# A change to a kernel

A Trainium2 kernel in raw Bass. Each change is traced through the code before it is run; then its result is given, and at the end why.

## The inputs

From the reference program:

~~~python
D_MODEL = 1024
BATCH = 1
SEQ = 256
DEPTH = 2
GRID_W = 64
CTX_LEN = 256
EPS = 1e-6
F_FLOOR = 1e-20
N_MOD = 6
HG_WIDTH = 512
HG_HEADS = 4
HG_DIM = HG_WIDTH // HG_HEADS
CHUNK = 16
SC_WIDTH = 512
SC_HALF = SC_WIDTH // 2
CONV_W = 3
IN_COLS = 5 * HG_WIDTH + 3 * SC_WIDTH
SPLITS = tuple(HG_WIDTH * i for i in range(1, 6)) + (5 * HG_WIDTH + SC_WIDTH, 5 * HG_WIDTH + 2 * SC_WIDTH)
PEER_HEADS = 8
PEER_QDIM = 256
PEER_HALF = PEER_QDIM // 2
N_KEYS = 128
N_EXPERTS = N_KEYS * N_KEYS
PEER_TOPK = 16
PEER_BLOCK = 128
N_MIXERS = 3
N_LAYERS_A = (DEPTH + 2) // N_MIXERS
N_LAYERS_B = (DEPTH + 1) // N_MIXERS
N_LAYERS_C = DEPTH // N_MIXERS
HEAD_DIM = 64
N_HEADS = D_MODEL // (2 * HEAD_DIM)
V_HEAD_DIM = 2 * HEAD_DIM
Q_BLOCK = 128
ROPE_THETA = 10000.0
D_FF = 4 * D_MODEL
HYENA_EMB_DIM = 33
HYENA_FILTER_ORDER = 64
HYENA_SHORT_WIDTH = 3
HYENA_DECAY_TARGET = 1e-2
HYENA_FAST_DECAY_PCT = 0.3
HYENA_SLOW_DECAY_PCT = 1.5
CONV_WIDTH = 31
NORM_EPS = 1e-6
LN_EPS = 1e-5
def setup_inputs(seed=0):
    out = dict(first_inputs(seed))
    for name, value in second_inputs(seed + 1).items():
        if name != "x":
            out[name + "_2"] = value
    return out
def setup_inputs(seed=0):
    import zlib
    import numpy as np
    out = dict(_drawn_inputs(seed))
    spreads = {}
    factors = {'ctx': 15.378,
     'c_ctx': 6.63,
     'norm_mlp_post_2': 2.872,
     'attn_lambda_2': 8.0,
     'attn_subln_2': 21.499,
     'hy_b_in_2': 4.31,
     'hy_b_short_2': 5.367,
     'hy_filt_freq_2': 3.697,
     'hy_b_out_2': 64.0,
     'norm_mix_pre_2': 2.779,
     'norm_mix_post_2': 2.839}
    for name, (base, spread) in spreads.items():
        noise = np.random.default_rng([zlib.crc32(name.encode()), seed]).standard_normal(out[name].shape)
        drawn = base * np.exp(spread * noise) if base else spread * noise
        out[name] = jnp.asarray(drawn.astype(out[name].dtype))
    for name, factor in factors.items():
        out[name] = (out[name] * factor).astype(out[name].dtype)
    return out
~~~

## The kernel

This version passes the check below. Parts that the changes do not touch are left out, as marked.

~~~python
from contextlib import ExitStack
import itertools
import numpy as np
import concourse.bass as bass
from concourse import mybir
from concourse.alu_op_type import AluOpType as ALU
ACT = mybir.ActivationFunctionType
AX = mybir.AxisListType.X
F32 = mybir.dt.float32
F32R = mybir.dt.float32r
U32 = mybir.dt.uint32
U8 = mybir.dt.uint8
P = 128
# ... lines 14 to 22 left out
PH, PK, TOPK = 8, 128, 16
NSEL = PH * TOPK
NEXP = PK * PK
# ... lines 26 to 46 left out
        self.split, self.m0 = split, m0
        self.count = count
def program(nc, A, out):
    ctx = ExitStack()
    place_of = {}
    def sb(name, shape, dt=F32):
        place_of[name] = -(-nc.sbuf_base // 32) * 32
        return ctx.enter_context(nc.sbuf_tensor(name, shape, dt))
    def rounded(name, shape, where, skip=0):
        return nc.alloc_sbuf_tensor_at(name, shape, F32R, offset=place_of[where] + 4 * skip)
    def sem(name):
        return ctx.enter_context(nc.semaphore(name))
    with ctx:
        ring = sb("ring", [P, 2, KT, CW])
        xs = sb("xs", [P, NT, D])
        cs = sb("cs", [P, NT, D])
        hA, hB = sb("hA", [P, NT, D]), sb("hB", [P, NT, D])
        hT = sb("hT", [P, KT, T])
        vec = sb("vec", [P, 3, D])
        GAIN, SCALE, SHIFT = range(3)
        GATE = SCALE
        pgate = sb("pgate", [P, D])
        mod_io = sb("mod_io", [P, 2, CW])
        ident = sb("ident", [P, P])
        mean_mat = sb("mean_mat", [P, P])
        masks = sb("masks", [P, 14, P], U8)
        iota16 = sb("iota16", [P, TOPK])
        states = sb("states", [P, 2, HEADS, P])
        lb = sb("lb", [P, 2, 2, HEADS])
        oml = sb("oml", [P, 2, 2, HEADS])
        convc = sb("convc", [P, 2, HEADS, 3])
        condS = sb("condS", [P, KT, 4])
        stat = sb("stat", [P, 16])
        eps = sb("eps", [P, 1])
        ARENA = 27776
        arena = sb("arena", [P, ARENA])
        W_HI = 2 * (FF // P) * T + NT * D
        hT_hi, hT_lo = rounded("hT_hi", [P, KT, T], "hT"), rounded("hT_lo", [P, KT, T], "hB")
        w_lo = rounded("w_lo", [P, 2, KT, CW], "ring")
        w_hi = rounded("w_hi", [P, 2, KT, CW], "arena", W_HI)
        hid_hi = rounded("hid_hi", [P, FF // P, T], "arena")
# ... lines 88 to 94 stand in the diff
                self.at = 0
            def take(self, *dims):
                n = int(np.prod(dims))
                flat = arena[:, self.at:self.at + n]
                self.at += n
                assert self.at <= ARENA, self.at
                if len(dims) == 1:
                    return flat
                names = "abcd"[:len(dims)]
                return flat.rearrange(f"p ({' '.join(names)}) -> p {' '.join(names)}",
                                      **{k: v for k, v in zip(names, dims)})
        ring_full = [sem(f"ring_full{s}") for s in range(2)]
        QUARTERS = 4
        part_full = [[sem(f"part_full{s}{q}") for q in range(QUARTERS)] for s in range(2)]
        high_done = sem("high_done")
        low_done = sem("low_done")
        tr_low = sem("tr_low")
        sq_done = sem("sq_done")
        hid_high = sem("hid_high")
        ring_done = sem("ring_done")
        bank_free = sem("bank_free")
        first_in = sem("first_in")
        consts_in = sem("consts_in")
        cond_ready = sem("cond_ready")
        bias_in = [sem(f"bias_in{s}") for s in range(2)]
        mod_stored = [sem(f"mod_stored{s}") for s in range(2)]
        masks_in = sem("masks_in")
        vec_full = sem("vec_full")
        vec_used = sem("vec_used")
        normed = sem("normed")
        tr_done = sem("tr_done")
        tr_out = sem("tr_out")
        lev_ready = sem("lev_ready")
        lev_mm = sem("lev_mm")
        scan_ready = sem("scan_ready")
        o_done = sem("o_done")
        o_sq = sem("o_sq")
        o_ms = sem("o_ms")
        o_root = sem("o_root")
        kr_turned = sem("kr_turned")
        kr_out = sem("kr_out")
# ... lines 136 to 142 left out
        gate_sub = sem("gate_sub")
        gate_exp = sem("gate_exp")
        picks = sem("picks")
# ... lines 146 to 156 left out
        held_out = sem("held_out")
        held_in = sem("held_in")
# ... lines 159 to 194 left out
        dve_step, act_step, pool_step = sem("dve_step"), sem("act_step"), sem("pool_step")
# ... lines 196 to 250 left out
        def mod(l, who, j):
            return mods[l, who, j * D:(j + 1) * D]
        def pre(l, who, g, j):
            return [(GAIN, g), (SHIFT, mod(l, who, j)), (SCALE, mod(l, who, j + 1))]
        X, C = 0, 1
        rows = {}
        rows["n_c0"] = pre(0, C, A["norm1_g"][0], 0)
        rows["r_c0"] = [(GATE, mod(0, C, 2))]
        rows["p_c0"] = pre(0, C, A["norm2_g"][0], 3)
        rows["n_x0"] = pre(0, X, A["norm1_g"][0], 0)
        rows["r_x0"] = [(GATE, mod(0, X, 2))]
        rows["p_x0"] = pre(0, X, A["norm2_g"][0], 3)
        rows["n_x1"] = pre(1, X, A["norm1_g"][1], 0)
        rows["n_c1"] = pre(1, C, A["norm1_g"][1], 0)
        rows["r_x1"] = [(GATE, mod(1, X, 2))]
        rows["p_x1"] = pre(1, X, A["norm2_g"][1], 3)
        rows["n_kv"] = pre(2, C, A["norm_mix_pre"][0], 0)
        rows["final"] = [(GAIN, A["final_g"])]
        rows["n_q"] = pre(2, X, A["norm_mix_pre"][0], 0)
        rows["o_0"] = [(GAIN, A["norm_mix_post"][0]), (GATE, mod(2, X, 2))]
        rows["n_m0"] = pre(2, X, A["norm_mlp_pre"][0], 3)
        rows["m_0"] = [(GAIN, A["norm_mlp_post"][0]), (GATE, mod(2, X, 5))]
        rows["n_h"] = pre(3, X, A["norm_mix_pre"][1], 0)
        rows["o_1"] = [(GAIN, A["norm_mix_post"][1]), (GATE, mod(3, X, 2)), (SHIFT, A["hy_b_out"])]
        rows["n_m1"] = pre(3, X, A["norm_mlp_pre"][1], 3)
        rows["m_1"] = [(GAIN, A["norm_mlp_post"][1]), (GATE, mod(3, X, 5))]
        stage_no, rows_in, total = {}, {}, 0
        for j, (name, rs) in enumerate(rows.items()):
            stage_no[name] = j
            total += 16 * len(rs)
            rows_in[name] = total
        norm_order = [s for s in rows if s[0] in "np" and s != "final"]
        norm_buf = {s: hB if s in ("n_x0", "p_x0", "n_x1", "n_kv") else hA for s in norm_order}
        norm_no = {s: j for j, s in enumerate(norm_order)}
        turn_no = {s: j for j, s in enumerate(
            ["n_c0", "p_c0", "n_x0", "p_x0", "n_x1", "n_c1", "p_x1", "n_kv", "kc", "n_q", "q", "kx", "ao",
             "n_m0", "n_h", "vv", "n_m1"])}
        parts_of = {"n_c0": L_in[0], "n_c1": L_in[2], "n_q": L_qkv,
                    "n_m0": L_up[0], "n_h": L_hin, "n_m1": L_up[1]}
        low_no = {s: j for j, s in enumerate(parts_of)}
        resid_no = {s: j for j, s in enumerate(
# ... lines 292 to 298 stand in the diff
        SELS = [(w, t, n, j) for j, (w, t, lo, hi) in enumerate(SEGS) for n in range(lo, hi)]
        SEG_END = list(itertools.accumulate(hi - lo for _, _, lo, hi in SEGS))
        PAIRS = [n // 2 for n in SEG_END]
        FIRST_PAIRS, ALL_PAIRS = PAIRS[4], PAIRS[6]
        def on_pe(j):
# ... lines 304 to 321 stand in the diff
            PICK_SLOTS[k] = [FIRST_PAIRS + 13 + 5 * j + i for i in range(5)]
        class Times:
            def __init__(self, norm, turn, base):
                self.norm, self.turn = norm, turn
                r = base + 4
                self.chunk = [[base, base, base + 1, base + 1], [base + 2, base + 2, base + 3, base + 3],
                              [r, r, r + 1, r + 1], [r + 1, r + 2, r + 2, r + 3]]
                self.chunk += [[r + 4 + 4 * c + b for b in range(4)] for c in range(4)]
                self.evict = [c[-1] + 1 for c in self.chunk]
# ... lines 331 to 343 stand in the diff
        SF, KF, SB, KB, Q, QF, QB, G, CG, BG = [a.take(HEADS, T) for _ in range(10)]
        HV = Q
        OSQ, ORS = SF, SB
        att = a.take(NT, HEADS, T)
        ivN = a.take(NT, HW)
        mixT = hT
        KRN = arena[:, 8 * 1024:10 * 1024].rearrange("p (d s h k) -> p d s h k", d=2, s=NT, h=HEADS)
        assert a.at <= MAIN
        a = Area()
        qrT = a.take(2 * PH, T)
        subk = a.take(2 * PH, PK)
        sc = a.take(2 * PH, PK)
        sc2 = [sc, qrT.rearrange("p j t -> p (j t)")[:, 0:2 * PH * PK].rearrange("p (j k) -> p j k", k=PK)]
        eqs2 = [b.rearrange("p j k -> p (j k)").rearrange("p (n a) -> p n a", a=TOPK) for b in sc2]
        cand = a.take(PH, TOPK, TOPK)
        vals = a.take(PH, 2, TOPK)
        vidx = a.take(PH, 2, TOPK).bitcast(U32)
        vidx_f = a.take(PH, 2, TOPK)
        top = a.take(PH, TOPK)
        pos = a.take(PH, TOPK).bitcast(U32)
        pos2 = a.take(2, NSEL).bitcast(U32)
        pos_f = a.take(2, NSEL)
        sel = a.take(2, NSEL)
        eidx_f = a.take(NSEL)
        zsum = a.take(PH)
        assert a.at <= MAIN
        a = Area()
        a.at = MAIN
        gates = a.take(2, NT, NSEL)
        eidx = a.take(2, NT, NSEL).bitcast(U32)
        uv = a.take(SLOTS, 2 * D)
        assert a.at >= W_HI + 2 * KT * CW
        ivN1 = uv[:, 0, 0:NT * HW].rearrange("p (t v) -> p t v", t=NT)
        assert MAIN + 2 * 2 * NT * NSEL // 2 + NT * HW <= W_HI
        acc = a.take(D)
        dots = a.take(4)
        coef = a.take(4)
        a = Area()
        kcN = a.take(NT, D)
        vN = a.take(2 * NT, D)
        kT = a.take(AH, 2 * T)
        assert a.at <= MAIN
# ... lines 386 to 394 left out
        assert a.at <= W_HI
        a.at = W_HI
# ... lines 397 to 401 left out
        a.at = 2 * (FF // P) * T
# ... lines 403 to 409 left out
        assert a.at >= 2 * (FF // P) * T
        idft = a.take(2, NT, T)
        assert a.at <= W_HI
        a.at = W_HI
        Vf = a.take(2, NT, D)
        vNat = a.take(NT, D)
        a.at = W_HI + 2 * KT * CW
# ... lines 417 to 426 left out
        f_spec = arena[:, a.at:a.at + 4 * D].rearrange("p (c d) -> p c d", c=2)
# ... lines 428 to 431 left out
        assert a.at <= MAIN
# ... lines 433 to 466 left out
        def weave(first, last, segment, *streams):
            due = [next(x, None) for x in streams]
            for g in range(first, last + 1):
                segment(g, first, last)
                for n, x in enumerate(streams):
                    while due[n] is not None and due[n] <= g:
                        due[n] = next(x, None)
            assert due == [None] * len(streams), due
# ... lines 475 to 478 left out
        def _(sp):
# ... lines 480 to 544 left out
            sp.wait_ge(picks, pick_no[0, 1, 3] + 1)
# ... lines 546 to 577 left out
        def _(pe):
# ... lines 579 to 684 left out
            def modulation(l):
                L = L_mod[l]
                for c in range(L.n):
                    o = ps[0:2, 2 * ((L.e0 + c) % 2), :]
                    for half in range(2):
                        yield MOD_AT[l] + 2 * c + half
# ... lines 691 to 713 left out
            def make_states(k, iv):
                for d, src in enumerate((KF, KB)):
# ... lines 716 to 781 left out
            def front_pieces(m):
                L, times, n = L_in[m], TIMES[m], {1: 1, 3: 2}[m]
# ... lines 784 to 800 left out
            def level_pieces(m):
                times, base = TIMES[m], {1: 9, 3: 25}[m]
# ... lines 803 to 833 left out
            def back_pieces(m):
                at = TIMES[m].tail
                yield at
                pe.wait_ge(scan_ready, 2)
                attend(m, range(2))
                yield at + 1
                attend(m, range(2, HEADS)).then_inc(o_done, 1)
                yield at + 3
                pe.wait_ge(bank_free, L_in[m].e0 + 7 + 3)
                mean_square(1, 2 * ((L_in[m].e0 + 7) % 2))
                yield OUT
                pe.wait_ge(mix_ready, 2)
                yield from out_pieces(L_out[m], OUT)
# ... lines 847 to 865 left out
            def peer_pieces(p, first):
                for c in range(first, 4):
                    for b in range(4):
                        yield WQ[p][c][b]
                        query(p, c, b)
                        if b == 2 and c > first:
                            yield WQ[p][c - 1][3] + 2
                            score(p, c - 1)
                yield WQ[p][3][3] + 2
                score(p, 3)
                yield WQ[p][3][3] + 3
                pe.wait_ge(score_out, 8 * p + 8)
# ... lines 878 to 892 left out
            def segment(g, first, last):
# ... lines 894 to 957 left out
            def filters():
                yield FILTERS + 1
                pe.wait_ge(filt_in, 16 * N_FILTER_TABS)
                for j in range(3):
                    if j:
                        yield FILTERS + 1 + 3 * j
# ... lines 964 to 967 left out
                for t in range(NT):
                    yield FILTERS + 10 + t
# ... lines 970 to 977 left out
                for part in range(2):
                    for ft in range(NT):
                        yield FILTERS + 14 + 2 * part + ft
# ... lines 981 to 990 left out
                yield FILTERS + 18
                pe.wait_ge(k_out, 2)
            def early_mods():
                yield 6
                modulation0(10, 11)
                yield 7
                modulation0(11, 12)
# ... lines 998 to 1004 left out
            weave(0, FIRST_PAIRS, segment,
                  itertools.chain(peer_pieces(0, 1), early_mods(), turn_norm_pieces("n_x0", TIMES[1].turn), front_pieces(1)),
                  level_pieces(1),
                  itertools.chain(back_pieces(1), turn_norm_pieces("p_x0", POST + 3), peer_pieces(1, 0),
                                  modulation(1), modulation(2), filters(),
                                  turn_norm_pieces("n_x1", TIMES[3].turn), front_pieces(3)), level_pieces(3))
# ... lines 1011 to 1033 left out
            weave(FIRST_PAIRS, ALL_PAIRS, segment,
                  itertools.chain(peer_pieces(2, 1), modulation(3), turn_norm_pieces("n_kv", KV + 3), kv_pieces()))
# ... lines 1036 to 1076 left out
        def _(act):
# ... lines 1078 to 1146 left out
            def modulation(l):
                for c in range(12):
                    yield MOD_AT[l] + 2 * c + 2
# ... lines 1150 to 1161 left out
                act.activation(s.rearrange("p h t -> p (h t)"), pair(L.e0 + c), ACT.Sigmoid)
                act.activation(k.rearrange("p h t -> p (h t)"), pair(L.e0 + c), ACT.Sigmoid,
                               scale=-1.0).then_inc(bank_free, 1)
                after(L, c)
            def take_chunk(L, c):
                if c == 2:
                    copy_features(L, 2, Q)
                elif c == 3:
                    copy_tokens(L, 3, ivN)
                else:
                    dst, func = {4: (CG, ACT.Copy), 5: (HV, ACT.Copy), 6: (BG, ACT.Copy), 7: (G, ACT.Silu)}[c]
                    copy_features(L, c, dst, func)
                after(L, c)
            def square_out(n):
                act.wait_ge(o_done, n + 1)
                act.activation(OSQ.rearrange("p h t -> p (h t)"), ps[:, 4:6, :].rearrange("p a b -> p (a b)"),
                               ACT.Square).then_inc(o_sq, 1)
            def root_out(n, bank):
                act.wait_ge(o_ms, n + 1)
                act.activation(ORS.rearrange("p h t -> p (h t)"), ps[:, bank:bank + 2, :].rearrange("p a b -> p (a b)"),
                               ACT.Sqrt, bias=eps[:, 0:1]).then_inc(o_root, 1)
            def take_states(k):
                act.wait_ge(kr_turned, k + 1)
                act.activation(KRN.rearrange("p d s h k -> p (d s) (h k)"), ps[:, 4:8, :], ACT.Copy).then_inc(kr_out, 1)
                act.wait_ge(st_done, k + 1)
                act.activation(states[:, :, :, :].rearrange("p d h v -> p d (h v)"), ps[:, 4:6, :],
                               ACT.Copy).then_inc(st_out, 1)
            def mixer0():
                L = L_in[0]
                for c in range(2):
                    forget(L, c)
                for c in range(2, 8):
                    take_chunk(L, c)
                modulation0(8, 9)
                square_out(0)
                root_out(0, 6)
                modulation0(9, 10)
                take_states(0)
            def front_pieces(m):
                L, times = L_in[m], TIMES[m]
# ... lines 1202 to 1208 stand in the diff
                    yield times.evict[c]
                    if c < 2:
                        forget(L, c)
                    else:
                        take_chunk(L, c)
            def back_pieces(m):
                at = TIMES[m].tail
                yield at + 2
                square_out(1)
                yield at + 4
                root_out(1, 2 * ((L_in[m].e0 + 7) % 2))
            def query_out(p, c):
                copy_features(L_wq[p], c, qrT[:, 4 * c:4 * c + 4, :])
            def take_score(p, c):
                for t in range(NT):
                    act.wait_ge(score_mm, 8 * p + 2 * c + t + 1)
                    act.activation(sc2[t][:, 4 * c:4 * c + 4, :].rearrange("p j k -> p (j k)"), ps[:, 4 + t, :],
                                   ACT.Copy).then_inc(score_out, 1)
            def peer_pieces(p, first):
                for c in range(first, 4):
                    yield WQ[p][c][3] + 1
                    if c > first:
                        take_score(p, c - 1)
                    query_out(p, c)
                yield WQ[p][3][3] + 3
# ... lines 1234 to 1240 stand in the diff
            def pick_exp(k):
                h = slice(k[2] * HQ, (k[2] + 1) * HQ)
                act.wait_ge(gate_sub, pick_no[k] + 1)
                act.activation(top[:, h, :], top[:, h, :], ACT.Exp).then_inc(gate_exp, 1)
            def pick_pieces(keys):
                for k in keys:
# ... lines 1247 to 1255 stand in the diff
                    act.wait_ge(dot_done, 2 * (g + 1))
                    act.activation(coef[:, c], dots[:, c], ACT.Gelu).then_inc(gelu_done, 1)
            def kv_pieces():
                for c, dst in enumerate((kcN[:, :, 0:CW], kcN[:, :, CW:D], vN[:, 0:NT, 0:CW], vN[:, 0:NT, CW:D])):
                    yield KV + 5 + 4 * c + 4
                    if c == 0:
                        act.wait_ge(picks, len(PICK_ORDER))
                    copy_tokens(L_kv, c, dst)
                yield from turn_pieces("kc", kT[:, :, 0:T], KV + 23)
            def filter_pieces():
                for j in range(3):
                    yield FILTERS + 1 + 3 * j
                    if j == 0:
                        act.wait_ge(f_arg, 1)
                    act.wait_ge(f_mm, j + 1)
                    act.activation(f_x[0:ORDER, :], ps[0:ORDER, 0, 0:T], ACT.Identity, scale=f_b[0:ORDER, 3:4],
                                   bias=f_b[0:ORDER, 4 + j:5 + j]).then_inc(f_lin, 1)
                    yield FILTERS + 3 + 3 * j
                    act.wait_ge(f_red, j + 1)
                    act.activation(f_hid[0:ORDER, :], f_x[0:ORDER, :], ACT.Sin).then_inc(f_sin, 1)
                for part in range(2):
                    yield FILTERS + 15 + 2 * part
                    act.wait_ge(k_mm, part + 1)
                    act.activation(f_spec[:, part], ps[:, 0:4, :].rearrange("p a b -> p (a b)"), ACT.Copy).then_inc(k_out, 1)
                    act.wait_ge(k_out, part + 1)
                    act.dma_start(spectra[part].rearrange("(t p) d -> p t d", p=P),
                                  f_spec[:, part].rearrange("p (t d) -> p t d", t=NT)).then_inc(spec_out, 16)
            def attention():
                for j in range(NT * AH):
                    b, par = 4 + 2 * (j % 2), j % 2
                    act.wait_ge(s_bias, j + 1)
                    if j >= 2:
                        act.wait_ge(a_turned, j - 1)
                    for half in range(2):
                        act.activation(prob[:, par, half, :], ps[:, b + half, :], ACT.Exp, scale=AD ** -0.5,
                                       bias=a_small[:, par, half:half + 1],
                                       accum_out=a_small[:, par, 2 + half:3 + half]).then_inc(s_exp, 1)
                    if j >= 1:
                        attention_out(j - 1)
                attention_out(NT * AH - 1)
# ... lines 1296 to 1305 left out
                               accum_out=ao_ms[:, j:j + 1]).then_inc(ao_sq, 1)
            def mlp(i):
                stream = [(L, c) for L in (L_up[i], L_down[i]) for c in range(8)]
                turn_norm(f"n_m{i}")
                L = L_up[i]
                for c in range(8):
                    n = 8 * i + c
                    sq = hid_sq[:, c % 2, :]
                    chunk_there(L, c)
                    if c >= 2:
                        act.wait_ge(hid, n - 1)
                    act.activation(sq, pair(L.e0 + c), ACT.Relu).then_inc(bank_free, 1)
                    act.wait_ge(bank_free, L.e0 + c + 3)
                    act.activation(sq, sq, ACT.Square).then_inc(sq_done, 1)
                    act.wait_ge(sq_done, n + 1)
                    act.activation(hid_hi[:, 4 * c:4 * c + 4, :].rearrange("p b t -> p (b t)"), sq, ACT.Copy).then_inc(hid_high, 1)
                    split_high(*stream[c + 2])
                L = L_down[i]
                for c in range(2, 8):
                    split_high(L, c)
                    if c in (5, 7):
                        b = 0 if c == 5 else 1
                        act.wait_ge(ring_done, L.g0 + 4 * b + 3 + 3)
                        e = L.e0 + b
                        act.activation(yM[:, :, b * CW:(b + 1) * CW], ps[:, 2 * (e % 2):2 * (e % 2) + 2, :],
                                       ACT.Copy).then_inc(bank_free, 1)
                root(2)
            act.wait_ge(lam_sums, 1)
            act.activation(lb[:, :, :, :], lb[:, :, :, :], ACT.Exp).then_inc(lam_exps, 1)
            def early_mods():
                for c in range(10, 12):
                    yield c - 1
                    modulation0(c, c + 1)
            modulation0(0, 4)
            root(0)
            modulation0(4, 6)
            split_high(L_in[0], 0)
            modulation0(6, 8)
            turn("n_c0", hT_hi)
            split_high(L_in[0], 1)
            mixer0()
# ... lines 1347 to 1357 stand in the diff
            turn_parts("n_c1")
            L = L_in[2]
            forget(L, 0)
            forget(L, 1)
            copy_tokens(L, 2, ivN1)
            take_states(1)
            square_out(2)
            root_out(2, 6)
            turn_norm("p_x1")
            peer_start(2)
            pick_exp((2, 0, 0))
            weave(FIRST_PAIRS, ALL_PAIRS, segment, peer_pieces(2, 1), gate_piece(3, FIRST_PAIRS), pick_pieces(PICK_ORDER[17:]), modulation(3),
                  norm_pieces("n_kv", KV), kv_pieces())
            root(0)
            wall_at(act, 0)
            turn_norm("n_q")
            for c, dst in enumerate((qN[:, :, 0:CW], qN[:, :, CW:D], kxN[:, :, 0:CW], kxN[:, :, CW:D],
                                     vN[:, NT:, 0:CW], vN[:, NT:, CW:D])):
                copy_tokens(L_qkv, c, dst)
                after(L_qkv, c)
            act.wait_ge(lam_sums, 2)
            act.activation(stat[:, 8:10], stat[:, 8:10], ACT.Exp).then_inc(lam_exps, 1)
            turn("q", qT)
            turn("kx", kT[:, :, T:2 * T])
            attention()
            turn("ao", hT)
            for c in range(2):
                copy_tokens(L_ao, c, yA[:, :, c * CW:(c + 1) * CW])
            root(2)
            wall_at(act, 1)
            mlp(0)
            wall_at(act, 2)
            act.wait_ge(tab_in, 16 * (N_ATT_TABS + N_HY_TABS))
            def spectrum(dst, n):
                for part in range(2):
                    act.wait_ge(k_mm, 2 * n + part + 1)
                    act.activation(dst[:, part].rearrange("p t (c d) -> p (t c) d", c=2), ps[:, 4:8, :],
                                   ACT.Copy).then_inc(k_out, 1)
            turn_norm("n_h")
            for c in range(6):
# ... lines 1398 to 1415 left out
        def _(dve):
# ... lines 1417 to 1480 left out
            def modulation(l):
                for c in range(12):
                    yield MOD_AT[l] + 2 * c + 2
# ... lines 1484 to 1552 left out
            def scan_update(l, queries, last):
# ... lines 1554 to 1564 left out
                for j, (b, f) in enumerate(todo):
# ... lines 1566 to 1676 left out
            def front_pieces(m):
                times, base, conv = TIMES[m], {1: 9, 3: 25}[m], {1: mixT[:, 4:8, :], 3: HV}[m]
# ... lines 1679 to 1694 left out
                        if d == 0:
                            ins.then_inc(lev_ready, 1)
                        else:
                            st.do(ins)
                            scan_update(lev, True, lambda ins: ins.then_inc(lev_ready, 1))
                        dve.wait_ge(lev_ready, base + i + 2)
                yield times.tail
                conv_centre(m, conv)
                yield times.tail + 1
                conv_sides(m, conv)
                yield times.tail + 2
                conv_gate(conv)
            def back_pieces(m):
                yield TIMES[m].tail + 5
                weigh_out(m, 1)
                for c in range(2):
                    yield OUT + 2 * c + 2
                    gated_chunk("r_x0", L_out[m], c, hB)
                residual("r_x0", L_out[m], xs, hB)
            def top16(values, index, source, rows_):
                for j in rows_:
                    st.do(dve.max(values(j)[:, 0:8], source(j)))
                st.settle()
                for j in rows_:
                    st.do(dve.max_index(index(j)[:, 0:8], values(j)[:, 0:8], source(j)))
                st.settle()
                for j in rows_:
                    st.do(dve.match_replace(source(j), values(j)[:, 0:8], source(j), NEG))
                st.settle()
                for j in rows_:
                    st.do(dve.max(values(j)[:, 8:16], source(j)))
                st.settle()
                for j in rows_:
                    st.do(dve.max_index(index(j)[:, 8:16], values(j)[:, 8:16], source(j)))
                st.settle()
            def pick(k, slots=None):
                p, t, q = k
                l, par, no = p // 2, p % 2, pick_no[k]
                sc, eqs = sc2[t], eqs2[t]
                slots = iter(slots or [0] * 5)
# ... lines 1735 to 1741 stand in the diff
                top16(lambda j: vals[:, j // 2, j % 2, :], lambda j: vidx[:, j // 2, j % 2, :],
                      lambda j: sc[:, j, :], range(2 * q * HQ, 2 * (q + 1) * HQ))
                yield next(slots)
                st.do(dve.tensor_copy(vidx_f[:, h], vidx[:, h]))
                st.do(dve.tensor_tensor(cand[:, h], vals[:, h, 0, :].unsqueeze(3).to_broadcast([P, HQ, TOPK, TOPK]),
                                        vals[:, h, 1, :].unsqueeze(2).to_broadcast([P, HQ, TOPK, TOPK]), ALU.add))
                st.settle()
                candr = cand.rearrange("p h a b -> p h (a b)")
                top16(lambda j: top[:, j, :], lambda j: pos[:, j, :], lambda j: candr[:, j, :], range(q * HQ, (q + 1) * HQ))
                yield next(slots)
                z = zsum[:, h].unsqueeze(2).to_broadcast([P, HQ, TOPK])
                st.do(dve.tensor_copy(zsum[:, h], top[:, h, 0]))
                st.settle()
                dve.tensor_tensor(top[:, h], top[:, h], z, ALU.subtract).then_inc(gate_sub, 1)
                posr = pos.rearrange("p h k -> p (h k)")[:, r]
                st.do(dve.tensor_scalar(pos2[:, 0, r], posr, 4, None, ALU.logical_shift_right))
                st.do(dve.tensor_scalar(pos2[:, 1, r], posr, TOPK - 1, None, ALU.bitwise_and))
                st.settle()
                st.do(dve.tensor_copy(pos_f[:, :, r], pos2[:, :, r]))
                st.settle()
                eq = eqs[:, r, :]
                eq4 = eq.rearrange("p (h k) a -> p h k a", h=HQ)
                for half in range(2):
                    st.do(dve.tensor_tensor(eq, pos_f[:, half, r].unsqueeze(2).to_broadcast([P, NQ, TOPK]),
                                            iota16[:, :].unsqueeze(1).to_broadcast([P, NQ, TOPK]), ALU.is_equal))
                    st.settle()
                    st.do(dve.tensor_tensor(eq4, eq4, vidx_f[:, h, half, :].unsqueeze(2).to_broadcast([P, HQ, TOPK, TOPK]),
                                            ALU.mult))
                    st.settle()
                    st.do(dve.reduce_sum(sel[:, half, r], eq, AX))
                    st.settle()
                    yield next(slots)
                st.do(dve.tensor_scalar(eidx_f[:, r], sel[:, 0, r], float(PK), float(l * NEXP), ALU.mult, ALU.add))
                st.settle()
                st.do(dve.tensor_tensor(eidx_f[:, r], eidx_f[:, r], sel[:, 1, r], ALU.add))
                st.settle()
                st.do(dve.tensor_copy(eidx[:, par, t, r], eidx_f[:, r]))
                dve.wait_ge(gate_exp, no + 1)
                st.do(dve.reduce_sum(zsum[:, h], top[:, h], AX))
                st.settle()
                st.do(dve.reciprocal(zsum[:, h], zsum[:, h]))
                st.settle()
                dve.tensor_tensor(gates[:, par, t, r].rearrange("p (h k) -> p h k", h=HQ), top[:, h], z, ALU.mult).then_inc(picks, 1)
                dve.wait_ge(picks, no + 1)
            def pick_pieces(keys):
                for k in keys:
                    yield from pick(k, PICK_SLOTS[k])
            def filter_pieces():
                yield FILTERS
# ... lines 1791 to 1795 left out
                for j in range(3):
                    yield FILTERS + 2 + 3 * j
# ... lines 1798 to 1807 left out
                for t in range(NT):
                    yield FILTERS + 10 + t
# ... lines 1810 to 1817 left out
                yield FILTERS + 12
# ... lines 1819 to 1823 left out
                yield FILTERS + 13
# ... lines 1825 to 1856 left out
            def flush(seg):
                p, t, lo, hi = SEGS[seg]
# ... lines 1859 to 1867 left out
                    dve.wait_ge(dve_added, dve_upto[SEG_END[seg]])
                    dve.tensor_tensor(acc, acc, sums, ALU.add).then_inc(sums_taken, 1)
                    dve.wait_ge(sums_taken, seg + 1)
                    st.do(dve.tensor_tensor(acc, acc, pgate[:, :], ALU.mult))
                    st.settle()
                else:
                    dve.tensor_tensor(acc, sums, pgate[:, :], ALU.mult).then_inc(sums_taken, 1)
                    dve.wait_ge(sums_taken, seg + 1)
                dst = peer_dst[p][:, t, :]
                dve.tensor_tensor(dst, dst, acc, ALU.add).then_inc(peer_out, 1)
                dve.wait_ge(peer_out, seg + 1)
            def segment(g, first, last):
                done = (2 * g - 2, 2 * g - 1) if g > first else ()
                for s in range(2):
                    if g < last:
                        dot(2 * g + s)
                    if s == 0:
                        for j in done:
                            weigh(j)
                    if done and not on_pe(done[s]):
                        add_row(done[s])
                if done and 2 * g in SEG_END:
                    flush(SEG_END.index(2 * g))
            def early_mods():
                for c in range(10, 12):
                    yield c - 1
                    modulation0(c, c + 1)
            def context_pieces():
                yield KV
                dve.wait_ge(ctx2_in, 16)
                yield from norm_pieces("n_kv", cs, KV)
            modulation0(0, 4)
            dve.wait_ge(consts_in, 16 * N_CONSTS)
            squares(cs, 0, hA)
            modulation0(4, 6)
            inverse(0)
            norm_scale("n_c0", cs)
            norm_shift("n_c0")
            modulation0(6, 8)
            turn_parts("n_c0")
# ... lines 1908 to 1917 stand in the diff
            L = L_in[2]
            for d in range(2):
                forget(2, d)
            for lev in range(LEVELS):
                if lev < LEVELS - 1:
                    scan_update(lev, False, st.do)
                    st.settle()
                else:
                    scan_update(lev, False, lambda ins: ins.then_inc(scan_ready, 1))
            weigh_out(3, 2)
            gated("r_x1", L_out[3], xs, hA)
            norm("p_x1", xs)
            run(pick((2, 0, 0)))
            weave(FIRST_PAIRS, ALL_PAIRS, segment, pick_pieces(PICK_ORDER[17:]), modulation(3), context_pieces())
            rms(xs, 0, hA)
            dve.wait_ge(vec_full, rows_in["final"])
            for t in range(NT):
                ins = dve.scalar_tensor_tensor(xs[:, t, :], xs[:, t, :], stat[:, t:t + 1], vec[:, GAIN, :], ALU.mult, ALU.mult)
                if t < NT - 1:
                    st.do(ins)
            ins.then_inc(resid, 1)
            dve.wait_ge(resid, resid_no["final"] + 1)
            dve.sem_inc(vec_used, 1)
            wall_at(dve, 0)
            norm("n_q", xs)
            dve.wait_ge(tab_in, 16 * N_ATT_TABS)
            for j in range(2):
                ins = dve.tensor_tensor_reduce(lam_tmp[:, j, :], lam_in[:, 2 * j, :], lam_in[:, 2 * j + 1, :], 1.0, 0.0,
                                               ALU.mult, ALU.add, stat[:, 8 + j:9 + j])
                if j == 0:
                    st.do(ins)
            ins.then_inc(lam_sums, 1)
            st.do(dve.tensor_scalar(subln, subln, 1.0 - LAM_INIT, None, ALU.mult))
            for src, e in ((qN, L_qkv.e0 + 1), (kxN, L_qkv.e0 + 3)):
                for c in range(2):
                    after(L_qkv, e - 1 - L_qkv.e0 + c)
                dve.wait_ge(bank_free, e + 3)
                for t in range(NT):
                    v = src[:, t, :]
                    a4 = v.rearrange("p (h c x f) -> p h c x f", h=2 * AH, c=2, x=2)
# ... lines 1958 to 2075 left out
        def _(pool):
# ... lines 2077 to 2081 left out
            for j, (p, t, n, seg) in enumerate(SELS):
                if n % NQ == 0:
                    pool.wait_ge(picks, pick_no[p, t, n // NQ] + 1)
# ... lines 2085 to 2090 left out
                at = bass.IndirectOffsetOnAxis(ap=eidx[:, p % 2, t, n:n + 1], axis=0)
                pool.indirect_dma_start(uv[:, j % SLOTS, :], None, A["peer_uv"], at).then_inc(uv_full[j % SLOTS], 16)
# ... lines 2093 to 2136 left out
def lay_out(i):
# ... lines 2138 to 2151 left out
    r["subkT"] = sk.transpose(0, 4, 1, 2, 3).reshape(sk.shape[0], P, 2 * PH, PK)
# ... lines 2153 to 2165 left out
def kernel(**inputs):
# ... lines 2167 to 2171 left out
    for name, v in {**lay_out(given), **tables()}.items():
        v = np.ascontiguousarray(v)
        arrays["in_" + name] = v
        A[name] = nc.dram_tensor("in_" + name, v.shape, mybir.dt.from_np(v.dtype), kind="ExternalInput").ap()
    out = nc.dram_tensor("out", (1, T, D), F32, kind="ExternalOutput").ap()
# ... lines 2177 to 2179 left out
~~~

## The check

Each version is built for the chip and then run in the instruction-level simulator with its race detector on. The run must end, and the outputs must be finite and agree with the reference within bounds. A version can fail by a data race, a semaphore race, a deadlock, NaN or inf, wrong values, a read of memory that it has not written, or a refusal by the build. The simulator fills memory that was never written with NaN and refuses most reads of bytes that still belong to an earlier tile. The race detector takes semaphore waits and drains, with what follows from them, as order. Queue order serves between TensorE's matmuls and transposes, except in the row-tile case below; on another engine it does not order a compute instruction's write after an earlier compute instruction's read, whatever the distance. It also counts as data races, when nothing orders them, two engines on one PSUM bank and 32-partition quadrant, reads included; two matmuls from different row tiles of one tiling mode into one bank and quadrant; and two Pool instructions in which different Q7 cores both read or both write the same 16 partitions, the cores being counted from each operand's start partition. A wait on an engine's compute instruction covers its earlier compute instructions. Most reads of SBUF or PSUM bytes last written under another tensor's name are refused, padding included.

## Change 1, to the kernel above

~~~diff
--- before.py
+++ after.py
@@ -88,7 +88,7 @@
         hid_lo = rounded("hid_lo", [P, FF // P, T], "arena", FF // P * T)
         ps = ctx.enter_context(nc.psum_tensor("ps", [P, 8, 512], F32))
         spectra = nc.dram_tensor("spectra", [2, T, D], F32, kind="Internal").ap()
-        held = nc.dram_tensor("held", [P, 2 * PH - 2 * PH // 4, PK], F32, kind="Internal").ap()
+        held = nc.dram_tensor("held", [P, PH, PK], F32, kind="Internal").ap()
         mods = nc.dram_tensor("mods", [4, 2, 6 * D], F32, kind="Internal").ap()
         class Area:
             def __init__(self):
@@ -292,7 +292,7 @@
             ["r_c0", "r_x0", "r_x1", "final", "o_0", "m_0", "o_1", "m_1"])}
         PARTS = 4
         HQ, NQ = PH // PARTS, NSEL // PARTS
-        SEGS = [(0, 0, 0, NSEL), (0, 1, 0, NQ), (1, 0, 0, NSEL), (1, 1, 0, NSEL), (0, 1, NQ, NSEL),
+        SEGS = [(0, 0, 0, NSEL), (0, 1, 0, 2 * NQ), (1, 0, 0, NSEL), (1, 1, 0, NSEL), (0, 1, 2 * NQ, NSEL),
                 (2, 0, 0, NSEL), (2, 1, 0, NSEL)]
         PEER_GATE = [mod(0, C, 5), mod(0, X, 5), mod(0, C, 5), mod(1, X, 5)]
         GATE_OF = [0, 0, 1, 1, 2, 3, 3]
@@ -304,18 +304,18 @@
             return (j % 2 == 1 and SELS[j][3] not in (3, 6)) or j < 24
         pe_upto = list(itertools.accumulate((on_pe(j) for j in range(len(SELS))), initial=0))
         dve_upto = [j - n for j, n in enumerate(pe_upto)]
-        PICK_ORDER = [(0, 0, 0), (0, 1, 0), (0, 0, 1), (0, 0, 2), (0, 0, 3),
+        PICK_ORDER = [(0, 0, 0), (0, 1, 0), (0, 0, 1), (0, 0, 2), (0, 0, 3), (0, 1, 1),
                       (1, 0, 0), (1, 0, 1), (1, 0, 2), (1, 0, 3), (1, 1, 0), (1, 1, 1), (1, 1, 2), (1, 1, 3),
-                      (0, 1, 1), (0, 1, 2), (0, 1, 3)]
+                      (0, 1, 2), (0, 1, 3)]
         PICK_ORDER += [(2, t, q) for t in range(NT) for q in range(PARTS)]
         pick_no = {k: j for j, k in enumerate(PICK_ORDER)}
         PICK_SLOTS = {}
-        for k, at in zip(PICK_ORDER[1:5], (0, 4, 7, 10)):
+        for k, at in zip(PICK_ORDER[1:6], (0, 4, 7, 10, 13)):
             PICK_SLOTS[k] = [at, at, at + 1, at + 1, at + 2]
-        for j, k in enumerate(PICK_ORDER[5:13]):
-            PICK_SLOTS[k] = [58 + 5 * j + i for i in range(5)]
-        for j, k in enumerate(PICK_ORDER[13:16]):
-            PICK_SLOTS[k] = [101 + 5 * j + i for i in range(5)]
+        for j, k in enumerate(PICK_ORDER[6:14]):
+            PICK_SLOTS[k] = [61 + 5 * j + i for i in range(5)]
+        for j, k in enumerate(PICK_ORDER[14:16]):
+            PICK_SLOTS[k] = [104 + 5 * j + i for i in range(5)]
         for k, at in zip(PICK_ORDER[17:20], (4, 7, 10)):
             PICK_SLOTS[k] = [FIRST_PAIRS + at + i // 2 for i in range(5)]
         for j, k in enumerate(PICK_ORDER[20:]):
@@ -331,13 +331,13 @@
                 self.queries = r + 3
                 self.level = [r + 4 + i for i in range(16)]
                 self.tail = r + 21
-        TIMES = {1: Times(4, 8, 10), 3: Times(PAIRS[3], PAIRS[3] + 3, PAIRS[3] + 5)}
-        OUT, POST = 41, 46
+        TIMES = {1: Times(4, 8, 13), 3: Times(PAIRS[3], PAIRS[3] + 3, PAIRS[3] + 5)}
+        OUT, POST = 44, 49
         WQ = {0: [[], [0, 0, 1, 1], [2, 2, 3, 3], [4, 4, 5, 5]],
-              1: [[52 + (4 * c + b) * 3 // 4 for b in range(4)] for c in range(4)]}
+              1: [[55 + (4 * c + b) * 3 // 4 for b in range(4)] for c in range(4)]}
         WQ[2] = [[FIRST_PAIRS + x for x in c] for c in WQ[0]]
-        MOD_AT = {1: 84, 2: 108, 3: FIRST_PAIRS + 36}
-        FILTERS = 136
+        MOD_AT = {1: 96, 2: 120, 3: FIRST_PAIRS + 36}
+        FILTERS = 148
         KV = FIRST_PAIRS + 66
         MAIN = 13 * 1024
         a = Area()
@@ -1202,7 +1202,7 @@
                 yield times.evict[0]
                 if m == 1:
                     act.wait_ge(held_out, 16)
-                    act.wait_ge(picks, 5)
+                    act.wait_ge(picks, 6)
                 else:
                     act.wait_ge(spec_out, 32)
                 for c in range(8):
@@ -1234,7 +1234,7 @@
                 take_score(p, 3)
                 if p == 0:
                     act.wait_ge(score_out, 8)
-                    act.dma_start(held, sc2[1][:, 2 * HQ:, :]).then_inc(held_out, 16)
+                    act.dma_start(held, sc2[1][:, 4 * HQ:, :]).then_inc(held_out, 16)
             def peer_start(p):
                 query_out(p, 0)
                 take_score(p, 0)
@@ -1247,9 +1247,9 @@
                     yield PICK_SLOTS[k][2]
                     pick_exp(k)
             def reload_piece():
-                yield PICK_SLOTS[0, 1, 1][0] - 2
-                act.wait_ge(picks, pick_no[0, 1, 1])
-                act.dma_start(sc2[1][:, 2 * HQ:, :], held).then_inc(held_in, 16)
+                yield PICK_SLOTS[0, 1, 2][0] - 2
+                act.wait_ge(picks, pick_no[0, 1, 2])
+                act.dma_start(sc2[1][:, 4 * HQ:, :], held).then_inc(held_in, 16)
             def segment(g, first, last):
                 if g < last:
                     c = slice((g % 2) * 2, (g % 2 + 1) * 2)
@@ -1347,11 +1347,11 @@
             turn_norm("p_c0")
             peer_start(0)
             pick_exp((0, 0, 0))
-            weave(0, FIRST_PAIRS, segment, peer_pieces(0, 1), pick_pieces(PICK_ORDER[1:5]),
+            weave(0, FIRST_PAIRS, segment, peer_pieces(0, 1), pick_pieces(PICK_ORDER[1:6]),
                   itertools.chain(early_mods(), gate_piece(0, 12), gate_piece(1, PAIRS[1] + 2), gate_piece(2, PAIRS[3] + 2)),
                   norm_pieces("n_x0", TIMES[1].norm, TIMES[1].turn), front_pieces(1), back_pieces(1),
                   itertools.chain(norm_pieces("p_x0", POST), peer_pieces(1, 0)),
-                  pick_pieces(PICK_ORDER[5:13]), reload_piece(), pick_pieces(PICK_ORDER[13:16]),
+                  pick_pieces(PICK_ORDER[6:14]), reload_piece(), pick_pieces(PICK_ORDER[14:16]),
                   itertools.chain(modulation(1), modulation(2), filter_pieces(), norm_pieces("n_x1", TIMES[3].norm)),
                   front_pieces(3))
             root(0)
@@ -1735,7 +1735,7 @@
                 yield next(slots)
                 h = slice(q * HQ, (q + 1) * HQ)
                 r = slice(q * NQ, (q + 1) * NQ)
-                if k == (0, 1, 1):
+                if k == (0, 1, 2):
                     dve.wait_ge(held_in, 16)
                 if p != 0 or t == 0 or q == 0:
                     dve.wait_ge(score_out, 8 * p + 2 * q + t + 1)
@@ -1908,10 +1908,10 @@
             mixer0()
             norm("p_c0", cs)
             run(pick((0, 0, 0)))
-            weave(0, FIRST_PAIRS, segment, pick_pieces(PICK_ORDER[1:5]), early_mods(),
+            weave(0, FIRST_PAIRS, segment, pick_pieces(PICK_ORDER[1:6]), early_mods(),
                   norm_pieces("n_x0", xs, TIMES[1].norm), front_pieces(1),
                   itertools.chain(back_pieces(1), norm_pieces("p_x0", xs, POST)),
-                  pick_pieces(PICK_ORDER[5:16]),
+                  pick_pieces(PICK_ORDER[6:16]),
                   itertools.chain(modulation(1), modulation(2), filter_pieces(), norm_pieces("n_x1", xs, TIMES[3].norm)),
                   front_pieces(3))
             norm("n_c1", cs)
~~~

### Trace

1. Hunks in order.
 - `held` goes from `[P, 12, PK]` to `[P, 8, PK]` in DRAM.
 - `SEGS` splits the second token tile of peer 0 at `2 * NQ` rather than `NQ`. `SEG_END`, `PAIRS`, `SELS` and `pe_upto` follow.
 - `PICK_ORDER` moves `(0,1,1)` to index 5. `PICK_SLOTS` is re-cut.
 - `TIMES[1]` base goes 10→13, `OUT` 41→44, `POST` 46→49, `WQ[1]` 52→55, `MOD_AT` 84/108→96/120, `FILTERS` 136→148.
 - The ACT wait in `front_pieces(1)` goes from `picks` 5 to 6.
 - The held store and reload use `sc2[1][:, 4 * HQ:, :]`, and the reload is keyed on `(0,1,2)`.
 - The weave lists use `[1:6]`, `[6:14]`, `[14:16]` and `[6:16]`. The DVE `held_in` wait moves to `(0,1,2)`.

2. Shapes. With PH=8 and PARTS=4, HQ=2 and NQ=32. `sc2[1]` has 16 rows, so `4 * HQ:` is rows 8..15, eight rows, equal to `PH`. `pick` reads rows `range(2 * q * HQ, 2 * (q + 1) * HQ)`: q=1 gives 4..7, q=2 gives 8..11, q=3 gives 12..15. The saved rows are exactly those of the two late picks. The DMA sides match.

3. Pick numbering. The list is (0,0,0)=0, (0,1,0)=1, (0,0,1..3)=2..4, (0,1,1)=5, eight of peer 1 = 6..13, (0,1,2)=14, (0,1,3)=15, (2,0,0)=16. The unchanged `[17:]` and `run(pick((2, 0, 0)))` still agree. `[1:6]` has five keys and five offsets. `[6:14]` has eight, `[14:16]` two. Every key of these slices gets slots.

4. Segments. Lengths are 128, 64, 128, 128, 64, 128, 128, so `SEG_END` = 128, 192, 320, 448, 512, 640, 768 and `PAIRS` = 64, 96, 160, 224, 256, 320, 384. `FIRST_PAIRS` stays 256 and all ends are even, so `if done and 2 * g in SEG_END` fires at 64, 96, 160, 224 and 256.

5. Do gathers get their picks in time? Pool waits `pick_no[p, t, n // NQ] + 1`. (0,1,1) is first gathered at j=160, pair 80, needs 6, which comes at slot 15. (1,0,0) is at j=192, pair 96, picked at 61..65. (1,1,0) is at pair 160, all peer 1 picks ending at 61+35+4=100. (0,1,2) is at j=448, pair 224, picked at 104..108. (0,1,3) ends at 113. Every wait looks backward; no cycle.

6. Is (0,1,1) missing a score wait? The line `if p != 0 or t == 0 or q == 0:` skips it, and `held_in` no longer guards it. Its rows come from `take_score` c=1, t=1, the fourth `score_out`. DVE has already passed pick (0,0,3), which waits 2*3+0+1 = 7. Seven from the in-program ACT sequence covers the fourth, and one DVE program carries that order. The suspicion closes on that earlier wait.

7. Does the early pick corrupt rows being saved? `eqs[:, r, :]` for q=1 is n=32..63 of 16 words, words 512..1023, which is rows 4..7. `match_replace` touches the same rows. The store reads rows 8..15, words 1024..2047. Disjoint. The store itself follows `act.wait_ge(score_out, 8)`.

8. Mixer 1 overlays `sc2`, `top`, `cand` and the rest. For base 13, chunk 0 is [13,13,14,14] and `evict[0]` is 15. ACT then waits `held_out` 16 and `picks` 6; 6 is the count after (0,1,1). DVE slots for (0,1,1) are [13,13,14,14,15]; after the fifth yield it finishes at g=15 with `picks` incremented. ACT issues `pick_exp` at slot index 2, g=14, where DVE reaches `gate_sub`. At g=15 the DVE segment runs before streams, and its `weigh` of pair 14 needs only ACT's earlier Gelu. DVE's pick stream stands before its mixer streams. No deadlock: the old 12-against-12 relation has become 15-against-15. PE writes of chunk 0 go to PSUM, not the overlaid arena. The DVE front lines are partly left out; its inputs come from the ACT evictions behind that wait.

9. Reuse of `top` and `vals` rows h for q=1: (0,0,1) ended with `dve.wait_ge(gate_exp, no + 1)` and `dve.wait_ge(picks, no + 1)` before (0,1,1) starts. `gates` and `eidx` at par 0, t 1, columns 32..63 are new cells, and peer 1 uses par 1. They stay until p=2, t=1, after `FIRST_PAIRS`. Nothing overwrites them early.

10. Reload. It is due at 104-2=102 with `picks` ≥ 14, all peer 1 picks, the last at slot 100. That covers every reader and writer of `sc2[1]`, including the `eqs2` writes. The DRAM read follows the `held_out` wait that ACT passed at g=15. DVE waits `held_in` 16 at (0,1,2), slot 104, and (0,1,3) comes after it on DVE. The ACT streams are ordered `[6:14]`, reload, `[14:16]`. Closed.

11. The middle. Mixer 1: r=17, tail 38; OUT 44, POST 49, WQ[1] 55..66, all shifted by 3 against picks at 61. Modulation PE slots are 96..119 and 120..143, ACT and DVE up to 144; filters start at 148 with the same gap of four. `pick_no[0, 1, 3] + 1` on SP is still 16. It is met at 113 rather than 115 while modulations start later, so an SP placement that precedes some modulation loads is met sooner relative to them. That SP placement itself is left out.

12. Filters against mixer 3. Filters end by 166. `TIMES[3]` = Times(224, 227, 229), `evict[0]` 231, with `spec_out` 32 awaited. The norm of `xs` at 224 follows the segment 3 flush, which DVE performs in `segment(224)` before its streams.

13. Does mixer 3 fit the weave? r=233: last chunk slot 233+4+12+3=252, `evict` 253, levels up to 252, tail 254. DVE `front_pieces` yields `times.tail + 2` = 256, and `range(first, last + 1)` includes 256, after which `due` becomes None. Exact fit, no slack. PE `level_pieces` lines are left out; the printed `Times` slots end at 254, and the tail slots of `back_pieces` are not in this weave for m=3.

14. Gates. `gate_piece(1, 98)` follows the flush of segment 1 at 96 and serves the flush at 160; `gate_piece(2, 226)` follows 224 and serves 256. `GATE_OF` is unchanged and matches the segment order. `on_pe` uses the segment index, so the PE sums and `dve_upto` recount themselves.

15. Weighing. No ordering, shape or value fault appears. The riskiest new access is pick (0,1,1) reading `sc2[1]` rows 4..7 without its own wait, closed by (0,0,3)'s `score_out` ≥ 7, with the later overlay held back by `act.wait_ge(picks, 6)`. The remaining doubt is the zero-slack end of the weave with some PE yields left out. The forecast is a pass.

Verdict before the run: it passes the check (chance of passing: 85 in 100).

### Result

The version passed the check. It also gave the right result on a Trainium2 chip.

## Why change 1 passed

A near version failed with a data race:

~~~text
RaceCondition: Single-core race (core 0)
READ(arena) without proper synchronization with prior op WRITE(arena) which is Activation instruction #110, but this READ is only synchronized with Activation instructions through #108.
Prior Instruction I-7452 : ACT Activation wait:S[gate_sub]>=6 out=[dt.float32@arena_set+11040:[[27776, 128], [1, 32]]] in=[dt.float32@arena_set+11040:[[27776, 128], [1, 32]], 0, 1, 0] func=ActivationFunctionType.Exp  update:S[gate_exp]++1
Current Instruction I-10251 : DVE TensorCopy wait:S[dve_step]>=440 out=[dt.float32@arena_set+12162:[[27776, 128], [1, 2]]] in=[dt.float32@arena_set+11040:[[27776, 128], [16, 2]]]  update:S[dve_step]++1
~~~

From that version to this one:

~~~diff
--- before.py
+++ after.py
@@ -1912,5 +1912,5 @@
                   norm_pieces("n_x0", xs, TIMES[1].norm), front_pieces(1),
                   itertools.chain(back_pieces(1), norm_pieces("p_x0", xs, POST)),
-                  pick_pieces(PICK_ORDER[5:16]),
+                  pick_pieces(PICK_ORDER[6:16]),
                   itertools.chain(modulation(1), modulation(2), filter_pieces(), norm_pieces("n_x1", xs, TIMES[3].norm)),
                   front_pieces(3))
~~~

Pick (0,1,1) moves from the late DVE list to the early one. It could most easily break there: each DVE pick must stand in exactly one stream. The passing code gives `pick_pieces(PICK_ORDER[1:6])` and `pick_pieces(PICK_ORDER[6:16])`, which meet at index 6.

The near version had `PICK_ORDER[5:16]`, so (0,1,1) stood in both streams with the slots [13,13,14,14,15]. `weave` runs every due stream at a slot, so the two copies interleave. At 14 the first raises `gate_sub` to 6 and yields again before `dve.wait_ge(gate_exp, no + 1)`, which comes only at 15. The second copy then executes `st.do(dve.tensor_copy(zsum[:, h], top[:, h, 0]))` while ACT's Exp may be writing `top`.

The message fits: 11040 is `top` at 11008 plus 2 heads of 16; 12162 is `zsum` at 12160 plus 2; the Exp waits `S[gate_sub]>=6`. That the TensorCopy is the second copy's is likely, as the message does not name the pick. The detector's rule, semaphore waits as order, comes from the check; the message says that the read was synchronized only through Activation #108.

In the passing version each pick stands in one stream only, and the late stream starts at slot 61, after the early one ends at 15. The moved pick's scores are covered by (0,0,3)'s wait for seven `score_out`, and the overlay by `act.wait_ge(picks, 6)`.

The trace in hindsight. Steps 6, 8 and 10 decided it: the earlier score wait, the overlay held back by six picks, and the reload after fourteen. 

The gap is in step 3: it counts ACT's `[6:14]` and `[14:16]` but never tests that DVE's `[1:6]` and `[6:16]` meet without overlap, which is what the near version got wrong.

The result settles step 13's zero-slack weave end (256 against `FIRST_PAIRS` = 256) and step 11's unseen SP placement for this version. Both rested on left-out lines, as did the DVE mixer lines in step 8.

To carry over. When a work item moves between slices of an ordered list that feed interleaved streams, check on each engine that the slices neither overlap nor leave a gap; a repeated item can run between another copy's signal and its wait.
